# Sliding-window attention: the value matmuls split by key halves over two PSUM banks, with the query banks and output evacuation rearranged to suit

A Trainium2 kernel in raw Bass, reviewed for correctness before it was run.

## The reference

~~~python
import math
import jax
import jax.numpy as jnp
from jax import lax
import numpy as np
D_MODEL = 1024
BATCH = 1
SEQ = 512
DEPTH = 4
N_MIXERS = 3
N_HEADS = 16
HEAD_DIM = 64
Q_DIM = N_HEADS * HEAD_DIM
N_KV_HEADS = 4
GQA_GROUP = N_HEADS // N_KV_HEADS
WINDOW = 128
BLOCK = 128
GMLP_WIDTH = D_MODEL
GMLP_CHUNK = 128
GMLP_GROUPS = 8
GMLP_GROUP_DIM = GMLP_WIDTH // GMLP_GROUPS
KV_RANK = 128
IDX_HEADS = 8
IDX_DIM = 64
TOPK_MAX = 256
REL_BUCKETS = 32
REL_MAX_DIST = 128
D_FF = 2816
CONV_WIDTH = 3
EPS = 1e-6
SWA_IN = (N_HEADS + 2 * N_KV_HEADS) * HEAD_DIM
DSA_SPLITS = (Q_DIM, Q_DIM + KV_RANK, Q_DIM + KV_RANK + IDX_HEADS * IDX_DIM, Q_DIM + KV_RANK + IDX_HEADS * IDX_DIM + IDX_DIM)
DSA_IN = DSA_SPLITS[3] + IDX_HEADS
kernel_name = 'hybrid_swa_gmlp_dsa_convffn'
def rms_norm(x, g):
    xf = x.astype(jnp.float32)
    y = xf * lax.rsqrt(jnp.mean(xf * xf, axis=-1, keepdims=True) + EPS)
    return (y * g.astype(jnp.float32)).astype(x.dtype)
def layer_norm(x, g, b):
    xf = x.astype(jnp.float32)
    mu = jnp.mean(xf, axis=-1, keepdims=True)
    var = jnp.mean(jnp.square(xf - mu), axis=-1, keepdims=True)
    y = (xf - mu) * lax.rsqrt(var + EPS) * g.astype(jnp.float32) + b.astype(jnp.float32)
    return y.astype(x.dtype)
def rel_bucket(dist):
    max_exact = REL_BUCKETS // 2
    d = jnp.maximum(dist, 0)
    df = jnp.maximum(d, 1).astype(jnp.float32)
    large = max_exact + (jnp.log(df / max_exact) / math.log(REL_MAX_DIST / max_exact) * (REL_BUCKETS - max_exact)).astype(jnp.int32)
    large = jnp.minimum(large, REL_BUCKETS - 1)
    return jnp.where(d < max_exact, d, large)
def to_blocks(t):
    b, s = t.shape[:2]
    return jnp.moveaxis(t.reshape((b, s // BLOCK, BLOCK) + t.shape[2:]), 1, 0)
def from_blocks(t):
    nb, b = t.shape[:2]
    return jnp.moveaxis(t, 0, 1).reshape((b, nb * BLOCK) + t.shape[3:])
def swa_sink_attention(x, w_in, sinks, w_out, rel_bias):
    b, s, _ = x.shape
    nb = s // BLOCK
    q, k, v = jnp.split(x @ w_in, [Q_DIM, Q_DIM + N_KV_HEADS * HEAD_DIM], axis=-1)
    q = q.reshape(b, s, N_KV_HEADS, GQA_GROUP, HEAD_DIM)
    def with_prev(t):
        t = t.reshape(b, nb, BLOCK, N_KV_HEADS, HEAD_DIM)
        prev = jnp.pad(t, ((0, 0), (1, 0), (0, 0), (0, 0), (0, 0)))[:, :-1]
        return jnp.moveaxis(jnp.concatenate([prev, t], axis=2), 1, 0)
    kw, vw = with_prev(k), with_prev(v)
    q_pos = jnp.arange(BLOCK)[:, None] + BLOCK
    k_pos = jnp.arange(2 * BLOCK)[None, :]
    dist = q_pos - k_pos
    band = (dist >= 0) & (dist < WINDOW)
    first = (jnp.arange(nb) == 0)[:, None, None]
    mask = band[None] & ~(first & (k_pos < BLOCK)[None])
    bias = rel_bias[rel_bucket(dist)].astype(jnp.float32)
    bias = bias.reshape(BLOCK, 2 * BLOCK, N_KV_HEADS, GQA_GROUP).transpose(2, 3, 0, 1)
    sink = sinks.astype(jnp.float32).reshape(N_KV_HEADS, GQA_GROUP)[..., None, None]
    scale = HEAD_DIM ** -0.5
    def block_attn(args):
        qb, kb, vb, mb = args
        sc = jnp.einsum('bqkgd,bskd->bkgqs', qb, kb).astype(jnp.float32) * scale + bias
        sc = jnp.where(mb, sc, -jnp.inf)
        m = jnp.maximum(jnp.max(sc, axis=-1, keepdims=True), sink)
        p = jnp.exp(sc - m)
        p = p / (jnp.sum(p, axis=-1, keepdims=True) + jnp.exp(sink - m))
        return jnp.einsum('bkgqs,bskd->bqkgd', p.astype(vb.dtype), vb)
    o = lax.map(block_attn, (to_blocks(q), kw, vw, mask))
    return from_blocks(o).reshape(b, s, Q_DIM) @ w_out
def chunked_gmlp(x, w_in, ln_g, ln_b, w_s, b_s, w_out):
    b, s, _ = x.shape
    nc = s // GMLP_CHUNK
    u, v = jnp.split(jax.nn.gelu(x @ w_in), 2, axis=-1)
    v = layer_norm(v, ln_g, ln_b).reshape(b, nc, GMLP_CHUNK, GMLP_GROUPS, GMLP_GROUP_DIM)
    causal = jnp.tril(jnp.ones((GMLP_CHUNK, GMLP_CHUNK), dtype=bool))
    ws = jnp.where(causal, w_s, jnp.zeros_like(w_s))
    mixed = jnp.einsum('gts,bnsgc->bntgc', ws, v) + b_s.T[:, :, None]
    return (u * mixed.reshape(b, s, GMLP_WIDTH)) @ w_out
def dsa_attention(x, w_in, kv_norm_g, kidx_norm_g, w_uk, w_uv, w_out, rel_bias):
    b, s, _ = x.shape
    top_k = min(TOPK_MAX, s // 4)
    q, c_kv, q_idx, k_idx, w_idx = jnp.split(x @ w_in, list(DSA_SPLITS), axis=-1)
    q = q.reshape(b, s, N_HEADS, HEAD_DIM)
    c_kv = rms_norm(c_kv, kv_norm_g)
    q_abs = jnp.einsum('bshd,rhd->bshr', q, w_uk)
    q_idx = q_idx.reshape(b, s, IDX_HEADS, IDX_DIM)
    k_idx = rms_norm(k_idx, kidx_norm_g)
    w_idx = w_idx * (IDX_HEADS ** -0.5 * IDX_DIM ** -0.5)
    key_pos = jnp.arange(s)
    scale = HEAD_DIM ** -0.5
    def block(args):
        n, qa, qi, wi = args
        q_pos = n * BLOCK + jnp.arange(BLOCK)
        sc = jax.nn.relu(jnp.einsum('bqhd,bsd->bqhs', qi, k_idx))
        sc = jnp.einsum('bqh,bqhs->bqs', wi, sc).astype(jnp.float32)
        sc = jnp.where(key_pos[None, :] <= q_pos[:, None], sc, -jnp.inf)
        _, idx = lax.top_k(sc, top_k)
        c_sel = jax.vmap(lambda c, i: c[i])(c_kv, idx)
        dist = q_pos[None, :, None] - idx
        bias = jnp.moveaxis(rel_bias[rel_bucket(dist)], -1, 1).astype(jnp.float32)
        logits = jnp.einsum('bqhr,bqkr->bhqk', qa, c_sel).astype(jnp.float32) * scale + bias
        logits = jnp.where((dist >= 0)[:, None], logits, -jnp.inf)
        p = jax.nn.softmax(logits, axis=-1).astype(c_sel.dtype)
        return jnp.einsum('bhqk,bqkr->bqhr', p, c_sel)
    nb = s // BLOCK
    o_lat = from_blocks(lax.map(block, (jnp.arange(nb), to_blocks(q_abs), to_blocks(q_idx), to_blocks(w_idx))))
    o = jnp.einsum('bshr,rhd->bshd', o_lat, w_uv).reshape(b, s, Q_DIM)
    return o @ w_out
def conv_ffn(x, w_up, conv_w, conv_b, w_down):
    h = x @ w_up
    ch = h.shape[-1]
    h = lax.conv_general_dilated(h, conv_w[:, None, :], window_strides=(1,), padding=((CONV_WIDTH - 1, 0),), dimension_numbers=('NWC', 'WIO', 'NWC'), feature_group_count=ch) + conv_b
    gate, val = jnp.split(h, 2, axis=-1)
    return (jax.nn.silu(gate) * val) @ w_down
def setup_inputs(seed: int = 0) -> dict:
    key = jax.random.key(seed)
    ks = list(jax.random.split(key, 128))
    def nrm(shape, scale):
        return jax.random.normal(ks.pop(), shape, jnp.float32) * scale
    def gain(n):
        return 1.0 + nrm((n,), 0.02)
    inp = {}
    inp['x'] = nrm((BATCH, SEQ, D_MODEL), 1.0)
    inp['rel_bias'] = nrm((REL_BUCKETS, N_HEADS), 0.5)
    for i in range(DEPTH):
        p = 'l%d_' % i
        inp[p + 'norm_pre_mix'] = gain(D_MODEL)
        inp[p + 'norm_post_mix'] = gain(D_MODEL)
        kind = i % N_MIXERS
        if kind == 0:
            inp[p + 'attn_w_in'] = nrm((D_MODEL, SWA_IN), D_MODEL ** -0.5)
            inp[p + 'attn_sinks'] = nrm((N_HEADS,), 0.5)
            inp[p + 'attn_w_out'] = nrm((Q_DIM, D_MODEL), Q_DIM ** -0.5)
        elif kind == 1:
            inp[p + 'gmlp_w_in'] = nrm((D_MODEL, 2 * GMLP_WIDTH), D_MODEL ** -0.5)
            inp[p + 'gmlp_ln_g'] = gain(GMLP_WIDTH)
            inp[p + 'gmlp_ln_b'] = nrm((GMLP_WIDTH,), 0.02)
            inp[p + 'gmlp_w_s'] = nrm((GMLP_GROUPS, GMLP_CHUNK, GMLP_CHUNK), GMLP_CHUNK ** -0.5)
            inp[p + 'gmlp_b_s'] = 1.0 + nrm((GMLP_GROUPS, GMLP_CHUNK), 0.02)
            inp[p + 'gmlp_w_out'] = nrm((GMLP_WIDTH, D_MODEL), GMLP_WIDTH ** -0.5)
        else:
            inp[p + 'dsa_w_in'] = nrm((D_MODEL, DSA_IN), D_MODEL ** -0.5)
            inp[p + 'dsa_kv_norm'] = gain(KV_RANK)
            inp[p + 'dsa_kidx_norm'] = gain(IDX_DIM)
            inp[p + 'dsa_w_uk'] = nrm((KV_RANK, N_HEADS, HEAD_DIM), KV_RANK ** -0.5)
            inp[p + 'dsa_w_uv'] = nrm((KV_RANK, N_HEADS, HEAD_DIM), KV_RANK ** -0.5)
            inp[p + 'dsa_w_out'] = nrm((Q_DIM, D_MODEL), Q_DIM ** -0.5)
        inp[p + 'norm_pre_ffn'] = gain(D_MODEL)
        inp[p + 'norm_post_ffn'] = gain(D_MODEL)
        inp[p + 'ffn_w_up'] = nrm((D_MODEL, 2 * D_FF), D_MODEL ** -0.5)
        inp[p + 'ffn_conv_w'] = nrm((CONV_WIDTH, 2 * D_FF), CONV_WIDTH ** -0.5)
        inp[p + 'ffn_conv_b'] = nrm((2 * D_FF,), 0.02)
        inp[p + 'ffn_w_down'] = nrm((D_FF, D_MODEL), D_FF ** -0.5)
    return inp
def reference(x, rel_bias,
              l0_norm_pre_mix, l0_norm_post_mix, l0_attn_w_in, l0_attn_sinks, l0_attn_w_out,
              l0_norm_pre_ffn, l0_norm_post_ffn, l0_ffn_w_up, l0_ffn_conv_w, l0_ffn_conv_b, l0_ffn_w_down,
              l1_norm_pre_mix, l1_norm_post_mix, l1_gmlp_w_in, l1_gmlp_ln_g, l1_gmlp_ln_b, l1_gmlp_w_s, l1_gmlp_b_s, l1_gmlp_w_out,
              l1_norm_pre_ffn, l1_norm_post_ffn, l1_ffn_w_up, l1_ffn_conv_w, l1_ffn_conv_b, l1_ffn_w_down,
              l2_norm_pre_mix, l2_norm_post_mix, l2_dsa_w_in, l2_dsa_kv_norm, l2_dsa_kidx_norm, l2_dsa_w_uk, l2_dsa_w_uv, l2_dsa_w_out,
              l2_norm_pre_ffn, l2_norm_post_ffn, l2_ffn_w_up, l2_ffn_conv_w, l2_ffn_conv_b, l2_ffn_w_down,
              l3_norm_pre_mix, l3_norm_post_mix, l3_attn_w_in, l3_attn_sinks, l3_attn_w_out,
              l3_norm_pre_ffn, l3_norm_post_ffn, l3_ffn_w_up, l3_ffn_conv_w, l3_ffn_conv_b, l3_ffn_w_down):
    mixers = [
        (l0_attn_w_in, l0_attn_sinks, l0_attn_w_out),
        (l1_gmlp_w_in, l1_gmlp_ln_g, l1_gmlp_ln_b, l1_gmlp_w_s, l1_gmlp_b_s, l1_gmlp_w_out),
        (l2_dsa_w_in, l2_dsa_kv_norm, l2_dsa_kidx_norm, l2_dsa_w_uk, l2_dsa_w_uv, l2_dsa_w_out),
        (l3_attn_w_in, l3_attn_sinks, l3_attn_w_out),
    ]
    norms = [
        (l0_norm_pre_mix, l0_norm_post_mix, l0_norm_pre_ffn, l0_norm_post_ffn),
        (l1_norm_pre_mix, l1_norm_post_mix, l1_norm_pre_ffn, l1_norm_post_ffn),
        (l2_norm_pre_mix, l2_norm_post_mix, l2_norm_pre_ffn, l2_norm_post_ffn),
        (l3_norm_pre_mix, l3_norm_post_mix, l3_norm_pre_ffn, l3_norm_post_ffn),
    ]
    ffns = [
        (l0_ffn_w_up, l0_ffn_conv_w, l0_ffn_conv_b, l0_ffn_w_down),
        (l1_ffn_w_up, l1_ffn_conv_w, l1_ffn_conv_b, l1_ffn_w_down),
        (l2_ffn_w_up, l2_ffn_conv_w, l2_ffn_conv_b, l2_ffn_w_down),
        (l3_ffn_w_up, l3_ffn_conv_w, l3_ffn_conv_b, l3_ffn_w_down),
    ]
    for i in range(DEPTH):
        pre_mix, post_mix, pre_ffn, post_ffn = norms[i]
        h = rms_norm(x, pre_mix)
        kind = i % N_MIXERS
        if kind == 0:
            m = swa_sink_attention(h, *mixers[i], rel_bias)
        elif kind == 1:
            m = chunked_gmlp(h, *mixers[i])
        else:
            m = dsa_attention(h, *mixers[i], rel_bias)
        x = x + rms_norm(m, post_mix)
        x = x + rms_norm(conv_ffn(rms_norm(x, pre_ffn), *ffns[i]), post_ffn)
    return x
_drawn_inputs = setup_inputs
def setup_inputs(seed=0):
    import zlib
    import numpy as np
    out = dict(_drawn_inputs(seed))
    spreads = {}
    factors = {'l0_attn_sinks': 2.736,
     'l1_gmlp_ln_g': 3.302,
     'l1_gmlp_ln_b': 3.334,
     'l1_gmlp_b_s': 2.727,
     'l1_norm_post_ffn': 2.734,
     'l2_norm_post_mix': 5.353,
     'l2_dsa_kv_norm': 5.234,
     'l2_norm_pre_ffn': 5.07,
     'l2_norm_post_ffn': 7.042,
     'l2_ffn_conv_b': 4.846,
     'l3_norm_pre_mix': 6.759,
     'l3_norm_post_mix': 31.069,
     'l3_attn_sinks': 50.724,
     'l3_norm_pre_ffn': 22.154,
     'l3_norm_post_ffn': 42.908,
     'l3_ffn_conv_b': 21.685}
    for name, (base, spread) in spreads.items():
        noise = np.random.default_rng([zlib.crc32(name.encode()), seed]).standard_normal(out[name].shape)
        drawn = base * np.exp(spread * noise) if base else spread * noise
        out[name] = jnp.asarray(drawn.astype(out[name].dtype))
    for name, factor in factors.items():
        out[name] = (out[name] * factor).astype(out[name].dtype)
    return out
~~~

## The kernel before

This version passed the check below.

Parts that the change does not touch are left out, as marked.

~~~python
import math
from contextlib import ExitStack
import numpy as np
import concourse.bass as bass
from concourse import mybir
P = 128
D = 1024
SEQ = 512
DEPTH = 4
KT = D // P
TT = SEQ // P
HEADS = 16
HD = 64
KV_HEADS = 4
PAIRS = HEADS // 2
FF = 2816
FFT = FF // P
GROUPS = 8
IDX_HEADS = 8
TOPK = 128
BUCKETS = 32
MAX_DIST = 128
EPS = 1e-6
RING = 4
RAW = 4
AHEAD = RING
KINDS = [i % 3 for i in range(DEPTH)]
IN_SLABS = {0: 12, 1: 16, 2: 16}
OUT_SLABS = D // P
UP_SLABS = 2 * FFT
LAYER_SLABS = [IN_SLABS[k] + OUT_SLABS + UP_SLABS + FFT for k in KINDS]
BASE = [sum(LAYER_SLABS[:i]) for i in range(DEPTH)]
SLABS = sum(LAYER_SLABS)
UNITS = PAIRS * TT
DOUBLES = UNITS // 2
ATT = {0: 0, 2: 1, 3: 2}
MASKED = -1.0e30
FUTURE = -1.0e38
TAKEN = -3.0e38
REV = 384
# ... lines 41 to 52 left out
def build(nc, slabs, x_in, gains, conv, sinks, rel_bias, onehot, wsT, ln_g, ln_b, b_s, kv_g, kidx_g, out):
    f32, f32r, bf16 = mybir.dt.float32, mybir.dt.float32r, mybir.dt.bfloat16
    ALU = mybir.AluOpType
    ACT = mybir.ActivationFunctionType
    AX = mybir.AxisListType
    bias_dram = [nc.dram_tensor(f"bias_dram{t}", [P, HEADS, 2 * P], f32, kind="Internal").ap() for t in range(2)]
    bias_rows = nc.dram_tensor("bias_rows", [HEADS, 2 * REV], f32, kind="Internal").ap()
    with ExitStack() as ctx:
        def sb(name, shape, dt=f32):
            return ctx.enter_context(nc.sbuf_tensor(name, shape, dt))
        def sem(name):
            return ctx.enter_context(nc.semaphore(name))
# ... lines 65 to 102 left out
        ps = ctx.enter_context(nc.psum_tensor("ps", [P, 8, SEQ], f32))
# ... lines 104 to 148 left out
        at_exp = sem("at_exp")
        at_recip = sem("at_recip")
        at_norm = sem("at_norm")
        at_pT = sem("at_pT")
        at_pT_ev = [sem(f"at_pT_ev{i}") for i in range(2)]
        at_values = sem("at_values")
        at_o_ev = sem("at_o_ev")
        sw_scores = sem("sw_scores")
        sw_added = sem("sw_added")
        sw_sink = sem("sw_sink")
        sw_exp = sem("sw_exp")
        sw_recip = sem("sw_recip")
        sw_norm = sem("sw_norm")
        sw_pT = sem("sw_pT")
        sw_pT_ev = sem("sw_pT_ev")
        sw_merged = sem("sw_merged")
        sw_parted = sem("sw_parted")
        sw_values = sem("sw_values")
        sw_o_ev = sem("sw_o_ev")
        v_ev = sem("v_ev")
        bn1 = sem("bn1")
        bn2 = sem("bn2")
        bn_ms = sem("bn_ms")
        bn_rt = sem("bn_rt")
        bn_r = sem("bn_r")
        ln1 = sem("ln1")
        ln2 = sem("ln2")
        ln_done = sem("ln_done")
        ws_masked = sem("ws_masked")
        u_ev = sem("u_ev")
        mix_done = sem("mix_done")
        mix_b = sem("mix_b")
        mix_u = sem("mix_u")
        ix_ss = sem("ix_ss")
        ix_ms = sem("ix_ms")
        ix_rt = sem("ix_rt")
        ix_r = sem("ix_r")
# ... lines 186 to 201 left out
        K_AT, Q_AT, QI_AT, SC_AT, KI_AT = 8, 16, 0, 4, 7
        WS = act[:, 8:10, :].rearrange("p a (g t) -> p (a g) t", t=P)
        LNG = act[:, 10:12, :]
        LNB = act[:, 12:14, :]
        BS = act[:, 14:16, :].rearrange("p a (g t) -> p (a g) t", t=P)
        U_AT = 16
        EXTRA = 5
        AFTER_POOL = {}
# ... lines 210 to 212 left out
        EARLY = 4
        SQUARES = TT + 2 * TT * (2 * DEPTH - 1) + TT - 1
        EARLY_TILES = {}
# ... lines 216 to 228 left out
        def early_made(c):
            n = max(b for b in EARLY_TILES if b <= c)
            return EARLY * (passed(n) - 1) + c - n + 1
        def weight_pair(part, n):
            if early(n):
                b = max(b for b in EARLY_TILES if b <= n)
                start = SEQ * EARLY_TILES[b][(n - b) // 2] + 2 * D * part
                return flat_act_r[:, start:start + 2 * D].rearrange("p (s d) -> p s d", s=2)
            return (w_hi, w_lo)[part][:, n % RING:n % RING + 2, :]
        def weight(part, c):
            if early(c):
                n = max(b for b in EARLY_TILES if b <= c)
# ... lines 241 to 251 left out
        AT_OUT = 6
        AT_LAG, AT_VALUES_LAG = 3, 4
        AT_SET = 10 * P
        flat_act = act.rearrange("p a b -> p (a b)")
        AT_A_HI = {2 * c + 6: c for c in range(OUT_SLABS)}
        AT_A_LO = {2 * c + 7: c for c in range(OUT_SLABS)}
        AT_FILL = {DOUBLES: (0, (0, 1)), DOUBLES + 1: (0, (2, 3)), DOUBLES + 2: (1, (0, 1)), DOUBLES + 3: (1, (2, 3))}
        AT_LAST_QUERY = {0: range(0, 3), 1: range(3, 6), 2: range(6, KT)}
        def at_tiles(d):
            return ((3, 0), (2, 1))[d % 2]
        def at_places(flat, start, d, i):
            first, second = ((t + 1) * P for t in at_tiles(d))
            start, w = (start, first) if i == 0 else (start + 2 * first, second)
            return flat[:, start:start + 2 * w].rearrange("p (e c) -> p e c", e=2)
        def at_scored(d, i):
            return at_places(flat_act, AT_SET * (d % 3), d, i)
        def at_probs_T(d, i):
            return at_places(flat_work, AT_SET * (d % 3), d, i)
        IDX_STEPS = (TT - 1) * IDX_HEADS // 2
        IDX_FILL = {1: ((4, 2, 6),), 3: ((4, 6, 8), (5, 0, 2)), 5: ((5, 2, 4),), 8: ((5, 4, 8),)}
        mask = g_pre[:, 0:(TT - 1) * SEQ // 2].bitcast(bf16).rearrange("p (t c) -> p t c", c=SEQ)
        def idx_step(i):
            return i // (TT - 1), i % (TT - 1) + 1
        SW_Q, SW_OUT, SW_PT = 4, 6, 7
        keep_cur = same_tile[:, :].bitcast(mybir.dt.int32)
        def window(b):
            return [t for t in (b - 1, b) if t >= 0]
        def tiles_of(d):
            return 2 * (d % 2), 2 * (d % 2) + 1
        def width(b):
            return len(window(b)) * P
        def sw_pair(d):
            start = 4 * (P + 1) * (d % 4)
            return flat_work[:, start:start + 4 * (P + 1)].rearrange("p (b e c) -> p b e c", b=2, e=2)
        def sw_scored(d, i):
            return sw_pair(d)[:, i, :, :]
        def sw_own(d):
            start = 16 * (P + 1) + SEQ * (d % 3)
            return flat_work[:, start:start + SEQ].rearrange("p (b e c) -> p b e c", b=2, e=2)
        def sw_previous(d):
            return vbuf[:, d % 3, SEQ // 2:SEQ // 2 + SEQ].rearrange("p (b e c) -> p b e c", b=2, e=2)
        def sw_scores_of(d):
            bank = 2 * (d % 2)
            return ps[:, bank:bank + 2, :]
        def sw_outputs(c):
            if c < 2:
                return a_hi[:, c, :], a_lo[:, c, :]
            return h_hi[:, c - 2, :], h_lo[:, c - 2, :]
        block = ctx.enter_context(nc.Block())
        @block.sync
        def _(sp):
            def load_x(t):
                sp.dma_start(x[:, t, :], x_in[0, toks(t), :]).then_inc(x_loaded[t], 16)
            load_x(0)
            load_x(1)
            sp.dma_start(g_pre[:, :], gains[0].partition_broadcast(P)).then_inc(gains_in, 16)
            for r in range(RAW):
                sp.dma_start(raw[:, r, :], slabs[r]).then_inc(raw_in[r], 16)
            load_x(2)
            load_x(3)
            def ring(c, i=0):
                sp.wait_ge(lo_made, 4 * i + (made(c) - RAW))
                sp.dma_start(raw[:, c % RAW, :], slabs[4 * i + c]).then_inc(raw_in[c % RAW], 16)
            def ring_slabs(first, end):
                loops = (end - first) // RAW
                with sp.Fori(0, loops) as i:
# ... lines 318 to 360 left out
        def _(pool):
# ... lines 362 to 376 left out
            def swa_probs(L):
                s, a = ATT[L] // 2, ATT[L]
                D0 = DOUBLES * s
                def sink_columns(d):
                    m = d // 2
                    pool.tensor_copy(sw_pair(d)[:, :, :, P], nsink[:, s, 2 * m:2 * m + 2].unsqueeze(1).to_broadcast([P, 2, 2]))\
                        .then_inc(sw_sink, 1)
                def part(d):
                    first = 1 if d % 2 == 0 else 0
                    own, previous = (places[:, first:2, :, :].rearrange("p b e c -> p (b e) c")
                                     for places in (sw_own(d), sw_previous(d)))
                    pool.wait_ge(sw_pT_ev, D0 + d + 1)
                    if d >= 3:
                        pool.wait_ge(sw_values, D0 + d - 2)
                    pool.affine_select(out=previous, in_=own, compare_op=ALU.is_gt, fill=0.0, base=0,
                                       pattern=[[0, 2 * (2 - first)], [-1, P]], channel_multiplier=1).then_inc(sw_parted, 1)
                    pool.affine_select(out=own, in_=own, compare_op=ALU.is_ge, fill=0.0, base=0,
                                       pattern=[[0, 2 * (2 - first)], [1, P]], channel_multiplier=-1).then_inc(sw_parted, 1)
                pool.wait_ge(nsink_made, 1)
                pool.wait_ge(q_ev, PAIRS * a + 1)
                def normalise(d):
                    b = tiles_of(d)[0]
                    pool.wait_ge(sw_recip, D0 + d + 1)
                    probs = sw_pair(d)[:, :, :, 0:P]
                    pool.tensor_tensor(probs, probs, rden[:, b:b + 2, :].unsqueeze(3).to_broadcast([P, 2, 2, P]), ALU.mult)\
# ... lines 402 to 449 left out
        def _(sc):
# ... lines 451 to 480 left out
            def norms(k, n):
                post, pre = k > 0, k < 2 * DEPTH
                def root(places, source, column, done):
                    if squares[0]:
                        sc.wait_ge(squared, squares[0])
# ... lines 486 to 488 left out
                    sc.activation(rt[:, column:column + 1], ss[:, column:column + 1], ACT.Sqrt,
                                  bias=eps[:, 0:1], scale=1.0 / D).then_inc(done, 1)
                def root_post(t):
                    if t < TT - 1:
# ... lines 493 to 502 left out
                def hi(t):
                    sc.wait_ge(xn_T, TT * k + t + 1)
                    sc.activation(h_hi[:, :, toks(t)], ps[:, 2 * t:2 * t + 2, :].rearrange(
                        "p a (k t) -> p (a k) t", t=P), ACT.Copy).then_inc(h_hi_made, 1)
                def store(t):
                    sc.wait_ge(x_new, TT * (k - 1) + t + 1)
# ... lines 509 to 534 left out
                for stage, number in order:
                    stage(number)
                    if k == 0 and stage is split_hi and number == n:
                        sc.wait_ge(rows_mm, 1)
                        sc.activation(flat_act[0:HEADS, D:D + 2 * REV].rearrange("p (t c) -> p t c", t=2),
                                      ps[0:HEADS, 6:8, 0:REV], ACT.Copy).then_inc(rows_sb, 1)
                    if k == 0 and stage is hi and number == 0:
                        sc.wait_ge(rows_sb, 1)
# ... lines 543 to 545 left out
                if not pre:
                    last_tile()
            def down(n0, tiles, ready, r0, parts=0, first=False):
                def a_part(c, i=0):
                    sc.wait_ge(ready, 4 * i + (r0 + c + 1))
                    if c < tiles - 4 and not (isinstance(i, int) and 4 * i + c < 2):
                        sc.wait_ge(w_used, 4 * i + (n0 + c - 1))
                    sc.wait_ge(consts_in, 16 * EXTRA)
                    sc.activation(input_places(c, tiles)[0], act[:, 4 * i + c, :], ACT.Copy).then_inc(a_hi_made, 1)
                if first:
                    a_part(0)
# ... lines 557 to 577 left out
            def attention(L):
                n, a = BASE[L], ATT[L]
                nw = n + IN_SLABS[2]
                def evac_pT(d):
# ... lines 582 to 585 left out
                    if d >= 3:
                        sc.wait_ge(at_values, d - 2)
                    sc.activation(at_probs_T(d, 0), ps[:, 4:6, 0:w], ACT.Copy).then_inc(at_pT_ev[0], 1)
                def exps(d):
                    for i in range(2):
# ... lines 591 to 596 left out
                def a_part(c):
                    sc.wait_ge(at_o_ev, 2 * c + 2)
                    if c == 2:
                        sc.wait_ge(w_used, nw)
                    sc.activation(sw_outputs(c)[0], act[:, Q_AT + c, :], ACT.Copy).then_inc(a_hi_made, 1)
                for d in range(DOUBLES + AT_VALUES_LAG + 1):
                    if AT_LAG < d < DOUBLES + AT_LAG:
# ... lines 604 to 607 left out
                        exps(d)
                    if d == 1:
                        sc.wait_ge(w_used, nw)
                        sc.activation(act[:, Q_AT + PAIRS - 1, :], ps[:, 7, :], ACT.Copy, scale=HD ** -0.5).then_inc(q_ev, 1)
                        split_hi(n + 15 + AHEAD)
                    if d == DOUBLES - 1:
                        sc.dma_start(g_pre[:, :], gains[4 * L + 2].partition_broadcast(P)).then_inc(gains_in, 16)
                sc.wait_ge(at_pT, 2 * DOUBLES)
                for j in range(EARLY):
                    split_early(nw + OUT_SLABS + j)
                for c in range(4):
                    split_hi(nw + c + AHEAD)
                root_table()
            def swa_mix(L):
                n, s = BASE[L], ATT[L] // 2
                D0, nq, nw = DOUBLES * s, n + 4, n + 12
                def evac_q(m):
                    sc.wait_ge(w_used, nq + m + 1)
                    sc.activation(act[:, Q_AT + m, :], ps[:, SW_Q + m % 2, :], ACT.Copy, scale=HD ** -0.5).then_inc(q_ev, 1)
                def evac_pT(d):
                    sc.wait_ge(sw_pT, D0 + d + 1)
                    if d >= 3:
                        sc.wait_ge(sw_values, D0 + d - 2)
                    sc.activation(sw_own(d), ps[:, SW_PT, :].rearrange("p (b e c) -> p b e c", b=2, e=2), ACT.Copy)\
                      .then_inc(sw_pT_ev, 1)
                def exps(d):
                    sc.wait_ge(sw_sink, D0 + d + 1)
                    for i, b in enumerate(tiles_of(d)):
                        sc.wait_ge(sw_added, 2 * (D0 + d) + i + 1)
                        for e in range(2):
                            places = sw_scored(d, i)[:, e, :]
                            last = sc.activation(places, places, ACT.Exp, bias=negm[:, b, e:e + 1], scale=-1.0,
                                                 accum_out=den[:, b, e:e + 1])
                    last.then_inc(sw_exp, 1)
                def a_part(c):
                    sc.wait_ge(sw_o_ev, PAIRS * s + c + 1)
                    if c == 2:
                        sc.wait_ge(w_used, nw)
                    sc.activation(sw_outputs(c)[0], act[:, c, :], ACT.Copy).then_inc(a_hi_made, 1)
                for c in range(4):
                    split_hi(n + c + AHEAD)
                evac_q(0)
                split_hi(nq + AHEAD)
                exp_table()
                for m in range(PAIRS):
                    if m in (2, 3):
                        a_part(m - 2)
                    if m == PAIRS - 1:
                        a_part(2)
                        a_part(3)
                    for d in (2 * m, 2 * m + 1):
                        if m >= 1:
                            evac_pT(d - 2)
                        exps(d)
                    if m + 1 < PAIRS:
                        evac_q(m + 1)
                        split_hi(nq + m + 1 + AHEAD)
                a_part(4)
                a_part(5)
                evac_pT(DOUBLES - 2)
                a_part(6)
                evac_pT(DOUBLES - 1)
                a_part(7)
                for j in range(EARLY):
                    split_early(nw + OUT_SLABS + j)
                for c in range(4):
                    split_hi(nw + c + AHEAD)
                root_table()
            def gmlp_in(L):
                n = BASE[L]
                for p in range(4):
                    sc.wait_ge(w_used, n + 2 * p + 2)
                    b = 2 * (p % 2)
                    sc.activation(vbuf[:, :, 256 * p:256 * p + 256],
                                  ps[:, b:b + 2, :].rearrange("p a (t c) -> p (a t) c", c=256),
                                  ACT.Gelu_apprx_tanh).then_inc(v_ev, 1)
# ... lines 684 to 694 left out
            def dsa_in(L):
# ... lines 696 to 708 left out
                def evac_qi(m):
                    sc.wait_ge(w_used, n + 2 + m + 1)
                    sc.activation(act[:, QI_AT + m, :], ps[:, 2 + m, :], ACT.Copy).then_inc(qi_ev, 1)
                def relu(i):
                    w = (idx_step(i)[1] + 1) * P
# ... lines 714 to 720 left out
                for i in range(IDX_STEPS):
                    if i == 2:
                        sc.wait_ge(ix_T, 2)
                        sc.activation(a_hi[:, 0, :], ps[:, 6, :], ACT.Copy).then_inc(c_hi_made, 1)
                    if i == 4:
                        evac_qi(2)
# ... lines 727 to 731 left out
                def evac_q(m, used):
                    sc.wait_ge(w_used, used)
                    sc.activation(act[:, Q_AT + m, :], ps[:, 4 + m % 4, :], ACT.Copy, scale=HD ** -0.5).then_inc(q_ev, 1)
                    split_hi(used - 1 + AHEAD)
                evac_q(0, n + 7)
                for o in range(16):
# ... lines 738 to 741 left out
                    dst = act[:, K_AT + o, :] if o < 8 else vbuf[:, (o - 8) // 2, (o % 2) * SEQ:(o % 2 + 1) * SEQ]
                    sc.activation(dst, ps[:, o % 4, :], ACT.Copy).then_inc(kvp_ev, 1)
                    if o % 8 == 7:
                        split_hi(n + 7 + o // 8 + AHEAD)
                for m in range(1, PAIRS - 1):
                    evac_q(m, n + 9 + m)
            def ffn_up(L, n0):
                def pair(c, i=0):
                    par = c % 2
                    n = 4 * i + (n0 + 2 * c)
                    for e in range(2):
# ... lines 753 to 757 left out
                        sc.activation(work[:, par, e * SEQ:(e + 1) * SEQ], ps[:, 2 * par + e, :], ACT.Identity,
                                      bias=conv_sb[:, L, t, 3:4], scale=conv_sb[:, L, t, 2:3]).then_inc(tap2, 1)
                    split_hi(n0 + 2 * c + AHEAD, i)
                    sc.wait_ge(tap0, 4 * i + (UP_SLABS * L + 2 * c + 1))
# ... lines 762 to 808 left out
        def _(ve):
# ... lines 810 to 822 left out
            def norms(k, n):
# ... lines 824 to 852 left out
                def last_tile():
                    t = TT - 1
                    ve.wait_ge(squared, SQUARES + 1)
                    ve.tensor_scalar(ms[:, t:t + 1], ss[:, t:t + 1], 1.0 / D, EPS, ALU.mult, ALU.add).then_inc(tail_ms, 1)
                    ve.wait_ge(x_new, p0 + t)
                    for half in range(2):
# ... lines 859 to 864 left out
                    for half in range(2):
                        ve.wait_ge(tail_z, half + 1)
                        cols = slice(half * SEQ, (half + 1) * SEQ)
                        ve.scalar_tensor_tensor(x[:, t, cols], work[:, 0, cols], rinv[:, t:t + 1], x[:, t, cols],
                                                ALU.mult, ALU.add).then_inc(x_new, 1)
                if not post:
                    order = (norm, 0), (norm, 1), (split_lo, n), (lo, 0), (lo, 1), (split_lo, n + 1), (split_lo, n + 2), \
# ... lines 872 to 879 left out
                if not pre:
                    last_tile()
            def down(n0, tiles, a0, first=False):
                def a_part(c, i=0):
                    hi, lo = input_places(c, tiles)
# ... lines 885 to 907 left out
            def attention(L):
# ... lines 909 to 939 left out
                def evac_pT(d):
# ... lines 941 to 944 left out
                    ve.tensor_copy(at_probs_T(d, 1), ps[:, 7, 0:2 * w].rearrange("p (e c) -> p e c", e=2))\
                      .then_inc(at_pT_ev[1], 1)
                def evac_o(d):
                    tiles = slice(0, TT, 3) if d % 2 == 0 else slice(1, 3)
                    ve.wait_ge(at_values, d + 1)
                    ve.tensor_copy(act[:, Q_AT + d // 2, :].rearrange("p (t c) -> p t c", c=P)[:, tiles, :],
                                   ps[:, AT_OUT, :].rearrange("p (t c) -> p t c", c=P)[:, tiles, :]).then_inc(at_o_ev, 1)
                def a_part(c):
                    hi, lo = sw_outputs(c)
                    ve.wait_ge(a_hi_made, 30 * L + c + 1)
                    ve.tensor_tensor(lo, act[:, Q_AT + c, :], hi.bitcast(f32), ALU.subtract).then_inc(a_made, 1)
                ve.wait_ge(bias_ready, BIAS_READY[a])
                ve.wait_ge(mask_made, TT - 1)
# ... lines 958 to 978 left out
            def swa_mix(L):
# ... lines 980 to 982 left out
                def scored(d):
                    first = 1 if d % 2 == 0 else 0
                    ve.wait_ge(sw_scores, D0 + d + 1)
                    both = sw_scores_of(d)[:, :, 2 * P * first:].rearrange("p e (b w c) -> p e b w c", w=2, c=P)
                    ve.copy_predicated(both[:, :, :, 0, :],
                                       keep_cur.unsqueeze(1).unsqueeze(1).to_broadcast([P, 2, 2 - first, P]),
                                       both[:, :, :, 1, :]).then_inc(sw_merged, 1)
                    if d >= 4:
                        ve.wait_ge(sw_pT, D0 + d - 3)
                    for i, b in enumerate(tiles_of(d)):
                        if i == first:
                            ve.wait_ge(sw_merged, D0 + d + 1)
                        for e in range(2):
                            h = 2 * (d // 2) + e
                            last = ve.tensor_tensor_reduce(
                                sw_scored(d, i)[:, e, 0:P], sw_scores_of(d)[:, e, 2 * P * i:2 * P * i + P],
                                bias[:, h, P:2 * P] if b == 0 else bias[:, h, 0:P],
                                scale=-1.0, scalar=nsink[:, s, h:h + 1], op0=ALU.add, op1=ALU.min,
                                accum_out=negm[:, b, e:e + 1])
                        last.then_inc(sw_added, 1)
                def recip(d):
                    b = tiles_of(d)[0]
                    ve.wait_ge(sw_exp, D0 + d + 1)
                    if d >= 2:
                        ve.wait_ge(sw_norm, D0 + d - 1)
                    ve.reciprocal(rden[:, b:b + 2, :], den[:, b:b + 2, :]).then_inc(sw_recip, 1)
                def evac_o(m):
                    ve.wait_ge(sw_values, D0 + 2 * m + 2)
                    ve.tensor_copy(act[:, m, :], ps[:, SW_OUT, :]).then_inc(sw_o_ev, 1)
                def a_part(c):
                    hi, lo = sw_outputs(c)
                    ve.wait_ge(a_hi_made, 30 * L + c + 1)
                    ve.tensor_tensor(lo, act[:, c, :], hi.bitcast(f32), ALU.subtract).then_inc(a_made, 1)
                for g in range(2):
                    ve.wait_ge(w_used, n + g + 1)
                    for e in range(2):
                        for half in range(2):
                            last = ve.tensor_copy(act[HD * half:HD * half + HD, K_AT + 2 * g + e, :],
                                                  ps[HD * e:HD * e + HD, g, :])
                    split_lo(n + g + AHEAD)
                ve.wait_ge(w_used, n + 4)
                ve.tensor_copy(vbuf[:, :, 0:256], ps[:, 2:4, :].rearrange("p a (t c) -> p (a t) c", c=256))\
                  .then_inc(kv_ready, 1)
                if L == 0:
                    ve.wait_ge(consts_in, 16 * EXTRA)
                    ve.tensor_scalar(nsink[:, :, :], sink_sb[:, :, :], -1.0, None, ALU.mult).then_inc(nsink_made, 1)
                split_lo(n + 2 + AHEAD)
                split_lo(n + 3 + AHEAD)
                split_lo(nq + AHEAD)
                ve.wait_ge(nsink_made, 1)
                ve.wait_ge(bias_ready, BIAS_READY[a])
                for m in range(PAIRS):
                    scored(2 * m)
                    if m == PAIRS - 1:
                        split_lo(nq + m + AHEAD)
                        a_part(2)
                        a_part(3)
                    scored(2 * m + 1)
                    recip(2 * m)
                    if m in (2, 3):
                        a_part(m - 2)
                    if 1 <= m < PAIRS - 1:
                        split_lo(nq + m + AHEAD)
                    recip(2 * m + 1)
                    if m >= 1:
                        evac_o(m - 1)
                a_part(4)
                a_part(5)
                a_part(6)
                evac_o(PAIRS - 1)
                a_part(7)
                for j in range(EARLY):
                    split_early(nw + OUT_SLABS + j)
                for c in range(4):
                    split_lo(nw + c + AHEAD)
            def gmlp_in(L):
                n = BASE[L]
                for p in range(4):
                    split_lo(n + 2 * p + AHEAD)
                    split_lo(n + 2 * p + 1 + AHEAD)
                ve.wait_ge(v_ev, 4)
                for t in range(TT):
                    for q in range(2):
                        last = ve.bn_stats(bnst[:, t, q, :], vbuf[:, t, q * SEQ:(q + 1) * SEQ])
# ... lines 1067 to 1071 left out
                ve.wait_ge(bn2, 1)
                ve.tensor_scalar(ms[:, 8:8 + TT], bnag[:, :, 1], 1.0, EPS, ALU.mult, ALU.add).then_inc(bn_ms, 1)
                ve.wait_ge(bn_rt, 1)
                ve.reciprocal(rinv[:, 8:8 + TT], rt[:, 8:8 + TT]).then_inc(bn_r, 1)
# ... lines 1076 to 1082 left out
                for t in range(TT):
                    ve.wait_ge(ln1, t + 1)
                    ve.tensor_tensor(two(vbuf[:, t, :]), two(vbuf[:, t, :]), LNG, ALU.mult).then_inc(ln2, 1)
                split_lo(n + 10 + AHEAD)
                for t in range(TT):
                    ve.wait_ge(ln2, t + 1)
                    ve.tensor_tensor(two(vbuf[:, t, :]), two(vbuf[:, t, :]), LNB, ALU.add).then_inc(ln_done, 1)
                split_lo(n + 11 + AHEAD)
                for g in range(GROUPS):
                    tmp = work[:, 0, SEQ * (g % 2):SEQ * (g % 2) + SEQ]
                    ve.wait_ge(mix_done, g + 1)
                    ve.tensor_tensor(tmp.rearrange("p (n t) -> p n t", t=P),
                                     ps[:, 4 + g % 4, :].rearrange("p (n t) -> p n t", t=P),
                                     BS[:, g:g + 1, :].to_broadcast([P, TT, P]), ALU.add).then_inc(mix_b, 1)
                    ve.wait_ge(mix_b, g + 1)
                    ve.wait_ge(u_ev, g + 1)
# ... lines 1099 to 1105 left out
            def dsa_in(L):
# ... lines 1107 to 1113 left out
                ve.tensor_scalar(ms[:, 8:12], ss[:, 8:12], 1.0 / P, EPS, ALU.mult, ALU.add)
                ve.tensor_scalar(ms[:, 12:16], ss[:, 12:16], 1.0 / HD, EPS, ALU.mult, ALU.add).then_inc(ix_ms, 1)
                ve.tensor_scalar(wi[:, :, :], pin[:, :, P + HD:P + HD + IDX_HEADS],
                                 IDX_HEADS ** -0.5 * HD ** -0.5, None, ALU.mult)
# ... lines 1118 to 1164 left out
            def ffn_up(L, n0):
                def pair(c, i=0):
                    par = c % 2
                    u0 = 4 * i + (UP_SLABS * L + 2 * c)
                    for tap, done, before, sh in ((1, tap1, tap2, 1), (0, tap0, tap1, 2)):
                        for e in range(2):
# ... lines 1171 to 1173 left out
                            ve.scalar_tensor_tensor(y, ps[:, 2 * par + e, 0:SEQ - sh], conv_sb[:, L, t, tap:tap + 1], y,
                                                    ALU.mult, ALU.add).then_inc(done, 1)
                    split_lo(n0 + 2 * c + AHEAD, i)
                    ve.wait_ge(silu_done, 2 * i + (FFT * L + c + 1))
# ... lines 1178 to 1207 left out
        def _(pe):
# ... lines 1209 to 1369 left out
            def attention(L, k):
                n, a = BASE[L], ATT[L]
                nw = n + IN_SLABS[2]
                def scores(d):
                    m = d // 2
                    pe.wait_ge(q_ev, PAIRS * a + m + 1)
                    if d < 2:
                        pe.wait_ge(mask_made, 1 if d == 0 else TT - 1)
# ... lines 1378 to 1393 left out
                def transposes_of(d):
                    for i, b in enumerate(at_tiles(d)):
                        w = (b + 1) * P
                        if d == 0 and i == 1:
                            pe.wait_ge(q_ev, PAIRS * (a + 1))
                        pe.wait_ge(at_norm, 2 * d + i + 1)
                        if d >= 1:
# ... lines 1401 to 1417 left out
                for d in range(DOUBLES + AT_VALUES_LAG):
                    if AT_LAG <= d < DOUBLES + AT_LAG:
                        transposes_of(d - AT_LAG)
                    if d == 0:
                        pe.wait_ge(q_ev, PAIRS * a + 4)
                    if d in AT_LAST_QUERY:
                        forward(n + 15, 0, 7, AT_LAST_QUERY[d])
# ... lines 1425 to 1442 left out
            def swa_mix(L, k):
# ... lines 1444 to 1446 left out
                def scores(d):
# ... lines 1448 to 1450 left out
                    if d % 2 == 0:
                        pe.wait_ge(q_ev, PAIRS * a + m + 1)
                    if d >= 2:
                        pe.wait_ge(sw_added, 2 * (D0 + d - 1))
                    for i, b in enumerate(tiles_of(d)):
                        t0, w = window(b)[0], width(b)
# ... lines 1457 to 1466 left out
                def transposes_of(d):
                    pe.wait_ge(sw_norm, D0 + d + 1)
                    if d >= 1:
                        pe.wait_ge(sw_pT_ev, D0 + d)
                    for i, b in enumerate(tiles_of(d)):
                        for e in range(2):
                            last = pe.transpose(ps[:, SW_PT, (2 * i + e) * P:(2 * i + e + 1) * P],
                                                sw_scored(d, i)[:, e, 0:P], ident[:, :])
                    last.then_inc(sw_pT, 1)
                def values(m):
                    g = m // 2
                    if m >= 1:
                        pe.wait_ge(sw_o_ev, PAIRS * s + m)
                    for d in (2 * m, 2 * m + 1):
                        pe.wait_ge(sw_parted, 2 * (D0 + d + 1))
                        for i, b in enumerate(tiles_of(d)):
                            for t in window(b):
                                probs = sw_own(d) if t == b else sw_previous(d)
                                for e in range(2):
                                    last = pe.matmul(ps[HD * e:HD * e + HD, SW_OUT, toks(b)],
                                                     vbuf[:, t, HD * g:HD * g + HD], probs[:, i, e, :],
                                                     start=t == window(b)[0], stop=t == b)
                        last.then_inc(sw_values, 1)
                def block_of(c, t):
                    return out_block(nw, c, t)
                def arrived(c):
                    out_arrived(L, nw, c)
                def queries(m, part):
                    if part[0] == 0 and m >= 2:
                        pe.wait_ge(q_ev, PAIRS * a + m - 1)
                    forward(nq + m, 0, SW_Q + m % 2, part)
                begin, rest = range(2), range(2, KT)
                second, last = range(2, 4), range(4, KT)
                queries(0, range(KT))
                queries(1, begin)
                for m in range(PAIRS):
                    scores(2 * m)
                    scores(2 * m + 1)
                    if m >= 1:
                        transposes_of(2 * m - 2)
                        if m == 1:
                            queries(2, second)
                        elif m + 1 < PAIRS:
                            queries(m + 1, begin)
                        else:
                            pe.wait_ge(q_ev, PAIRS * (a + 1))
                            arrived(0)
                            block_of(0, 2)
                        transposes_of(2 * m - 1)
                    if m == 0:
                        queries(1, rest)
                        queries(2, begin)
                    elif m == 1:
                        queries(2, last)
                    elif m + 1 < PAIRS:
                        queries(m + 1, rest)
                    else:
                        for c in range(1, 4):
                            arrived(c)
                            block_of(c, 2)
                    if m >= 1:
                        values(m - 1)
                transposes_of(DOUBLES - 2)
                pe.wait_ge(sw_added, 2 * DOUBLES * (s + 1))
                block_of(0, 0)
                block_of(1, 0)
                transposes_of(DOUBLES - 1)
                block_of(2, 0)
                block_of(3, 0)
                block_of(0, 1)
                block_of(1, 1)
                values(PAIRS - 1)
                block_of(2, 1)
                block_of(3, 1)
                pe.wait_ge(sw_pT_ev, DOUBLES * (s + 1))
                pe.wait_ge(sw_o_ev, PAIRS * (s + 1))
                for c in range(4):
                    block_of(c, 3).then_inc(w_used, 1)
                out_rest(L, nw, k)
# ... lines 1546 to 1568 left out
            def dsa_in(L):
                n, a = BASE[L], ATT[L]
                def small_transposes(part):
                    pe.wait_ge(ix_n, 2 - part)
                    for t in range(TT):
                        last = pe.transpose(ps[:, 6 + part, toks(t)],
# ... lines 1575 to 1617 left out
                for m in range(1, PAIRS - 1):
                    if m == 1:
                        pe.wait_ge(qi_ev, IDX_HEADS // 2)
                    if m >= 4:
                        pe.wait_ge(q_ev, PAIRS * a + m - 3)
                    forward(n + 8 + m, 0, 4 + m % 4)
            def ffn_up(L, n0):
# ... lines 1625 to 1663 left out
BIAS_READY = [1, 2, 3]
def lay_out(inputs):
    def forward(w):
        n = w.shape[1] // P
        return list(w.reshape(KT, P, n, P).transpose(2, 1, 0, 3).reshape(n, P, D))
# ... lines 1669 to 1706 left out
def kernel(**inputs):
# ... lines 1708 to 1711 left out
    args = [nc.dram_tensor(n, a.shape, mybir.dt.from_np(a.dtype), kind="ExternalInput").ap() for n, a in arrays.items()]
    out = nc.dram_tensor("out", (1, SEQ, D), mybir.dt.float32, kind="ExternalOutput").ap()
# ... lines 1714 to 1717 left out
~~~

## The change

For the first six head pairs of the sliding-window mixer, each value product is split into two 64-key halves. They run as separate row tiles of the PE array, one into `SW_OUT` and one into a new bank `SW_OUT_LAST`, and the triangular structure of the masks lets the second matmuls cover only 64 queries. ScalarE copies the second bank into `act`, and VectorE adds the first bank to it. Bank 5 is freed by sending every query projection except the second to bank 4. VectorE's evacuation moves one pair later so that it does not stall on the new copy.

~~~diff
--- before.py
+++ after.py
@@ -163,8 +163,9 @@
         sw_pT_ev = sem("sw_pT_ev")
         sw_merged = sem("sw_merged")
         sw_parted = sem("sw_parted")
         sw_values = sem("sw_values")
+        sw_last_ev = sem("sw_last_ev")
         sw_o_ev = sem("sw_o_ev")
         v_ev = sem("v_ev")
         bn1 = sem("bn1")
         bn2 = sem("bn2")
@@ -271,9 +272,10 @@
         IDX_FILL = {1: ((4, 2, 6),), 3: ((4, 6, 8), (5, 0, 2)), 5: ((5, 2, 4),), 8: ((5, 4, 8),)}
         mask = g_pre[:, 0:(TT - 1) * SEQ // 2].bitcast(bf16).rearrange("p (t c) -> p t c", c=SEQ)
         def idx_step(i):
             return i // (TT - 1), i % (TT - 1) + 1
-        SW_Q, SW_OUT, SW_PT = 4, 6, 7
+        SW_Q, SW_OUT, SW_OUT_LAST, SW_PT = 4, 6, 5, 7
+        SW_SPLIT = PAIRS - 2
         keep_cur = same_tile[:, :].bitcast(mybir.dt.int32)
         def window(b):
             return [t for t in (b - 1, b) if t >= 0]
         def tiles_of(d):
@@ -292,8 +294,10 @@
             return vbuf[:, d % 3, SEQ // 2:SEQ // 2 + SEQ].rearrange("p (b e c) -> p b e c", b=2, e=2)
         def sw_scores_of(d):
             bank = 2 * (d % 2)
             return ps[:, bank:bank + 2, :]
+        def sw_query_bank(m):
+            return SW_Q + (m == 1)
         def sw_outputs(c):
             if c < 2:
                 return a_hi[:, c, :], a_lo[:, c, :]
             return h_hi[:, c - 2, :], h_lo[:, c - 2, :]
@@ -622,9 +626,9 @@
                 n, s = BASE[L], ATT[L] // 2
                 D0, nq, nw = DOUBLES * s, n + 4, n + 12
                 def evac_q(m):
                     sc.wait_ge(w_used, nq + m + 1)
-                    sc.activation(act[:, Q_AT + m, :], ps[:, SW_Q + m % 2, :], ACT.Copy, scale=HD ** -0.5).then_inc(q_ev, 1)
+                    sc.activation(act[:, Q_AT + m, :], ps[:, sw_query_bank(m), :], ACT.Copy, scale=HD ** -0.5).then_inc(q_ev, 1)
                 def evac_pT(d):
                     sc.wait_ge(sw_pT, D0 + d + 1)
                     if d >= 3:
                         sc.wait_ge(sw_values, D0 + d - 2)
@@ -643,26 +647,31 @@
                     sc.wait_ge(sw_o_ev, PAIRS * s + c + 1)
                     if c == 2:
                         sc.wait_ge(w_used, nw)
                     sc.activation(sw_outputs(c)[0], act[:, c, :], ACT.Copy).then_inc(a_hi_made, 1)
+                def evac_last(m):
+                    sc.wait_ge(sw_values, D0 + 2 * m + 2)
+                    sc.activation(act[:, m, :], ps[:, SW_OUT_LAST, :], ACT.Copy).then_inc(sw_last_ev, 1)
                 for c in range(4):
                     split_hi(n + c + AHEAD)
                 evac_q(0)
                 split_hi(nq + AHEAD)
                 exp_table()
                 for m in range(PAIRS):
-                    if m in (2, 3):
-                        a_part(m - 2)
                     if m == PAIRS - 1:
                         a_part(2)
                         a_part(3)
                     for d in (2 * m, 2 * m + 1):
                         if m >= 1:
                             evac_pT(d - 2)
                         exps(d)
+                        if d in (4, 6):
+                            a_part(m - 2)
                     if m + 1 < PAIRS:
                         evac_q(m + 1)
                         split_hi(nq + m + 1 + AHEAD)
+                    if 1 <= m <= SW_SPLIT:
+                        evac_last(m - 1)
                 a_part(4)
                 a_part(5)
                 evac_pT(DOUBLES - 2)
                 a_part(6)
@@ -1007,9 +1016,13 @@
                         ve.wait_ge(sw_norm, D0 + d - 1)
                     ve.reciprocal(rden[:, b:b + 2, :], den[:, b:b + 2, :]).then_inc(sw_recip, 1)
                 def evac_o(m):
                     ve.wait_ge(sw_values, D0 + 2 * m + 2)
-                    ve.tensor_copy(act[:, m, :], ps[:, SW_OUT, :]).then_inc(sw_o_ev, 1)
+                    if m < SW_SPLIT:
+                        ve.wait_ge(sw_last_ev, SW_SPLIT * s + m + 1)
+                        ve.tensor_tensor(act[:, m, :], act[:, m, :], ps[:, SW_OUT, :], ALU.add).then_inc(sw_o_ev, 1)
+                    else:
+                        ve.tensor_copy(act[:, m, :], ps[:, SW_OUT, :]).then_inc(sw_o_ev, 1)
                 def a_part(c):
                     hi, lo = sw_outputs(c)
                     ve.wait_ge(a_hi_made, 30 * L + c + 1)
                     ve.tensor_tensor(lo, act[:, c, :], hi.bitcast(f32), ALU.subtract).then_inc(a_made, 1)
@@ -1032,8 +1045,10 @@
                 ve.wait_ge(nsink_made, 1)
                 ve.wait_ge(bias_ready, BIAS_READY[a])
                 for m in range(PAIRS):
                     scored(2 * m)
+                    if m >= 2:
+                        evac_o(m - 2)
                     if m == PAIRS - 1:
                         split_lo(nq + m + AHEAD)
                         a_part(2)
                         a_part(3)
@@ -1043,10 +1058,9 @@
                         a_part(m - 2)
                     if 1 <= m < PAIRS - 1:
                         split_lo(nq + m + AHEAD)
                     recip(2 * m + 1)
-                    if m >= 1:
-                        evac_o(m - 1)
+                evac_o(PAIRS - 2)
                 a_part(4)
                 a_part(5)
                 a_part(6)
                 evac_o(PAIRS - 1)
@@ -1486,16 +1500,38 @@
                                     last = pe.matmul(ps[HD * e:HD * e + HD, SW_OUT, toks(b)],
                                                      vbuf[:, t, HD * g:HD * g + HD], probs[:, i, e, :],
                                                      start=t == window(b)[0], stop=t == b)
                         last.then_inc(sw_values, 1)
+                def values_by_halves(m):
+                    g = m // 2
+                    first, last = (slice(HD * half, HD * half + HD) for half in range(2))
+                    if m >= 1:
+                        pe.wait_ge(sw_o_ev, PAIRS * s + m)
+                    for d in (2 * m, 2 * m + 1):
+                        pe.wait_ge(sw_parted, 2 * (D0 + d + 1))
+                        for i, b in enumerate(tiles_of(d)):
+                            own, previous = sw_own(d)[:, i], sw_previous(d)[:, i]
+                            for wide, narrow in ((True, False), (False, True)) if b else ((True, False),):
+                                for half, (keys, bank) in enumerate(((first, SW_OUT), (last, SW_OUT_LAST))):
+                                    if b == 0 or wide == (half == 0):
+                                        t, probs = b, own
+                                    else:
+                                        t, probs = b - 1, previous
+                                    queries_of = slice(0, P) if wide else (first, last)[half]
+                                    for e in range(2):
+                                        done = pe.matmul(
+                                            ps[HD * e:HD * e + HD, bank, b * P + queries_of.start:b * P + queries_of.stop],
+                                            vbuf[keys, t, HD * g:HD * g + HD], probs[keys, e, queries_of],
+                                            start=wide, stop=not wide or b == 0)
+                        done.then_inc(sw_values, 1)
                 def block_of(c, t):
                     return out_block(nw, c, t)
                 def arrived(c):
                     out_arrived(L, nw, c)
                 def queries(m, part):
                     if part[0] == 0 and m >= 2:
-                        pe.wait_ge(q_ev, PAIRS * a + m - 1)
-                    forward(nq + m, 0, SW_Q + m % 2, part)
+                        pe.wait_ge(q_ev, PAIRS * a + (1 if m == 2 else m))
+                    forward(nq + m, 0, sw_query_bank(m), part)
                 begin, rest = range(2), range(2, KT)
                 second, last = range(2, 4), range(4, KT)
                 queries(0, range(KT))
                 queries(1, begin)
@@ -1523,9 +1559,11 @@
                     else:
                         for c in range(1, 4):
                             arrived(c)
                             block_of(c, 2)
-                    if m >= 1:
+                    if 1 <= m <= SW_SPLIT:
+                        values_by_halves(m - 1)
+                    elif m > SW_SPLIT:
                         values(m - 1)
                 transposes_of(DOUBLES - 2)
                 pe.wait_ge(sw_added, 2 * DOUBLES * (s + 1))
                 block_of(0, 0)
~~~

## The check

The check is the build for the chip, then a run in the instruction-level simulator with its race detector on. The run must end, and the outputs must be finite and agree with the reference within bounds. The ways it can end:

A. it passes
B. a data race: two accesses to the same memory (SBUF, PSUM or DRAM) that nothing orders, a PSUM bank conflict among them
C. a semaphore race: a wait that different increments can meet, or an increment or clear that is not ordered with a wait and can change what the wait sees
D. deadlock or hang: instructions wait on each other for ever, whether the build finds the cycle, the simulator stops, or the run times out
E. NaN or inf turns up in an output or on the way
F. wrong values: finite, but they differ from the reference by more than the check allows
G. a read of memory that was never written or still holds another tile's data, or an access out of bounds
H. the build refuses the kernel: no space, an operand or instruction that the hardware rules do not allow, or a check of the builder such as low-precision accumulation
I. the chip stops the program with an error

## The review, before the run

**Masks and coverage: safe.** `part` keeps key ≤ query in the own block and key > query in the previous one.
- Keys 0–63 need the own block for all queries and the previous block only for queries 0–63.
- Keys 64–127 need the previous block for all queries and the own block only for queries 64–127.
- `wide == (half == 0)` and `(first, last)[half]` select exactly these pieces.
- For `b == 0` both halves take the own block at full width, so every column of both banks is written.

**Accumulation bits: safe.** For each bank and `e`, the order is wide with start, narrow without start, then the next tile. A later start clears bits only for finished groups. Each row half keeps its own bank, so two row tiles never write the same bank. The stop flag covers only 64 of the 128 columns; the Trainium skill's PSUM page says that flag has no observable effect.

**Shapes: safe.** `vbuf[keys, ...]` and `probs[keys, ...]` start at the same partition, 0 or 64. The output starts at `HD * e`.

**Query bank 4: safe.** `queries(2)` waits for one evacuation and `queries(m)` for m, so the previous occupant has been read. Bank 5 passes from query 1 to `values_by_halves(0)` after `scores(2)` has waited for `PAIRS * a + 2`.

**Counts: safe.** `sw_last_ev` rises six per layer, matching `SW_SPLIT * s + m + 1`. `sw_values` still rises once per d and `sw_o_ev` once per pair.

**Reuse of the two output banks among the split pairs: safe.** `values_by_halves(m)` waits for `sw_o_ev` at m. `evac_o(m-1)` raises it after waiting for `sw_last_ev`, so both banks have been read.

**`act[:, m, :]`: safe.** ScalarE writes it, VectorE adds after `sw_last_ev`, and ScalarE's `a_part` reads after `sw_o_ev`.

**Deadlock: none found.** In trip m, `values_by_halves(m-1)` needs `evac_o(m-2)`. That follows `scored(2m)` on VectorE and needs `evac_last(m-2)` from ScalarE's trip m-1. `a_part(0)` and `a_part(1)`, moved after `exps(4)` and `exps(6)`, have their `evac_o` available.

**Bank 5 passing to the output projection: not closed.** `block_of(c, 2)` fills banks 4 and 5. `norms` reads tile t from `ps[:, 2 * t:2 * t + 2, :]`, and at that point the other six banks hold scores, values and transposes. Its guard is unchanged: `pe.wait_ge(q_ev, PAIRS * (a + 1))`. That was enough when only queries used banks 4 and 5. Now `values_by_halves(5)` fills bank 5 in PE's trip 6, and `evac_last(5)` reads it.

ScalarE's trip 6 runs `evac_pT(10)`, `exps(12)`, `evac_pT(11)`, `exps(13)`, `evac_q(7)`, `split_hi`, `evac_last(5)`. The final `q_ev` increment therefore comes before that read and says nothing about it.

The other waits that PE passes before `block_of(0, 2)` in trip 7:
- `scores(14)` and `scores(15)` need `sw_added` for d = 12 and 13. VectorE by then has waited only for `evac_last(4)`, in `evac_o(4)`.
- `transposes_of(12)` needs `sw_norm` D0+13, which rests on `exps(12)`, and `sw_pT_ev` D0+12, which is `evac_pT(11)`. Both precede `evac_last(5)`.
- `arrived(0)` should need only the first output part and weight slab, made several trips earlier; its body is not shown.

The first PE wait that covers the read is `arrived(2)`: `a_part(2)` on VectorE follows `evac_o(5)`. `values(6)` covers it too. Both come after `block_of(0, 2)` has begun overwriting bank 5. So a PE write and a ScalarE read of the same bank are unordered, in both sliding-window layers. Timing may usually keep them apart, but a detector that follows semaphores should report it. A wait for `sw_last_ev >= SW_SPLIT * (s + 1)` before `block_of(0, 2)` would close it.

This handover deserves the least trust.

Chances: A 0.15, B 0.74, C 0.02, D 0.03, E 0.01, F 0.02, G 0.01, H 0.01, I 0.01.

Forecast: B.

## The result

The version failed with a data race.

~~~text
PsumBankConflict: PSUM bank conflict (core 0): PE WRITE(ps) and the earlier Activation READ(ps) both use PSUM bank 5, partitions 0-31, and nothing orders them: the earlier instruction is Activation instruction #121 and engine PE is only synchronized with Activation instructions through #119. Two engines may not access one 2048-byte PSUM bank within the same 32-partition quadrant at the same time, reads included and whether or not their bytes overlap (here partitions 0-127 on Activation and 0-127 on PE): the bank is one single-ported RAM per partition and the hardware does not arbitrate. On trn2 the NEFF runs to completion and NRT reports TRAINIUM_NC_ERROR_TYPE_PSUM_COLLISION (NRT_EXEC_COMPLETED_WITH_ERR, code 1004), a colliding read can return corrupted data and a colliding Activation or DVE write is mostly dropped; measured for every pairing of a PE write, an Activation read or write and a DVE read or write in one block, clean across quadrants and across banks. Order the two with a semaphore wait, or put them on different banks. (neuron-cc's scheduler fences such pairs, in a pass concourse does not run; Tile serializes the accesses to each PSUM bank.)
Prior Instruction I-1177 : ACT Activation wait:S[sw_values]>=12 out=[dt.float32@act_set+2560:[[12288, 128], [1, 512]]] in=[dt.float32@ps_set+2560:[[4096, 128], [1, 512]], 0, 1, 0] func=ActivationFunctionType.Copy  update:S[sw_last_ev]++1
Current Instruction I-7420 :  PE Matmult out=[dt.float32@ps_set+2560:[[4096, 128], [1, 512]]] in=[dt.float32r@w_hi_set+512:[[4096, 128], [1, 512]], dt.float32r@a_hi_set+256:[[1024, 128], [1, 128]]] start_tensor_calc=True stop_tensor_calc=False tile_size=(128, 128) tile_position=(0, 0) 
~~~

## The repair

A later version passed the same check. Against the failing version:

~~~diff
--- before.py
+++ after.py
@@ -1540,18 +1540,19 @@
                     scores(2 * m + 1)
                     if m >= 1:
                         transposes_of(2 * m - 2)
                         if m == 1:
                             queries(2, second)
                         elif m + 1 < PAIRS:
                             queries(m + 1, begin)
                         else:
                             pe.wait_ge(q_ev, PAIRS * (a + 1))
+                            pe.wait_ge(sw_last_ev, SW_SPLIT * (s + 1))
                             arrived(0)
                             block_of(0, 2)
                         transposes_of(2 * m - 1)
                     if m == 0:
                         queries(1, rest)
                         queries(2, begin)
                     elif m == 1:
                         queries(2, last)
                     elif m + 1 < PAIRS:
~~~

## Why

The fault is a bank handover whose guard was not changed when the bank gained a second reader. Before the change, in this mixer's loop, banks 4 and 5 held only query projections until `block_of(0, 2)`. Their last readers were `evac_q(6)` and `evac_q(7)`, and both raise `q_ev`. In PE's trip 7, `pe.wait_ge(q_ev, PAIRS * (a + 1))` was therefore enough before `block_of(0, 2)` reused the two banks for the output projection.

After the change, `sw_query_bank` leaves bank 5 with only query 1, and `SW_OUT_LAST` is 5. The last reader of bank 5 before the output projection is now `evac_last(5)`, which raises `sw_last_ev`. PE does not wait for that semaphore anywhere.

The tool's two instructions can be identified by arithmetic.
- The earlier one waits `S[sw_values]>=12`, which is `D0 + 2 * m + 2` with D0 = 0 and m = 5. It writes `act_set+2560`, which is 5 × 512, and reads `ps_set+2560`, which is bank 5. It is `evac_last(5)` in the first sliding-window layer.
- The current one writes all 512 columns of bank 5 and reads 128 columns from `a_hi_set+256`. That is part 0, token tile 2, so it is the bank 5 half of `block_of(0, 2)`.

ScalarE's trip 6 ends with `evac_q(7)`, `split_hi`, `evac_last(5)`. The tool counts the read as Activation instruction #121 and PE as synchronized through #119. That fits a wait on the last `q_ev` at #119 with one `split_hi` instruction at #120. The body of `split_hi` is not shown, so the numbering is an inference, but the order of the three is in the code.

The other printed waits that PE passes before `block_of(0, 2)` do not help. `scores(15)` needs `sw_added` at 28, reached by `scored(13)`; VectorE has by then waited only for `evac_last(4)`, in `evac_o(4)`. `transposes_of(12)` needs `normalise(12)`, which rests on `exps(12)`, and `evac_pT(11)`. Both of these precede `evac_last(5)` on ScalarE. `evac_o(5)`, which does wait for it, comes after `scored(14)` on VectorE, and the first printed PE wait for its `sw_o_ev` is in `values(6)`, after the `block_of(c, 2)` calls.

The repair is one line: `pe.wait_ge(sw_last_ev, SW_SPLIT * (s + 1))` before `arrived(0)` and `block_of(0, 2)`. `evac_last` runs six times per layer, for m − 1 = 0 to 5, so the value 6 (12 in the second such layer) means that `evac_last(5)` has completed. Only ScalarE raises the semaphore, in program order.

This is a cure, because the read now completes before the write can start. It adds no cycle: `evac_last(5)` needs `values_by_halves(5)`, which PE issues in trip 6, ahead of the new wait in trip 7. The old `q_ev` wait stays in place, but bank 4 does not rest on it alone: `evac_q(7)` comes before `evac_last(5)` in ScalarE's program, and `scores(14)` waits for the same `q_ev` value. The repair shown has no other line, and the repaired version passed.

The failing run stopped in the first layer. That the second sliding-window layer had the same gap follows from the shared code and was not seen in that run. How close in time the two accesses come is also not settled.

## On a chip

It could do harm on a chip: the Trainium skill's PSUM page says that a TensorE write and a ScalarE read of one bank and quadrant at the same time are not arbitrated, end in status 1004 and mostly return wrong data. If the write came wholly first, by the code `evac_last(5)` would copy output-projection sums in place of pair 5's second half. Whether the timing on a chip would bring the two together is shown nowhere.

## The review in hindsight

The forecast was right, in letter, place and instruction pair. The deciding step was to ask, for bank 5, which instruction reads it last and which semaphore that instruction raises, then to list ScalarE's trip 6 in order: "The final `q_ev` increment therefore comes before that read and says nothing about it." Walking PE's remaining waits one by one closed the indirect routes that the printed code shows, and the proposed wait is the line of the repair.

One flaw: it states as fact that "The first PE wait that covers the read is `arrived(2)`". The body behind `arrived` is left out, and the printed code has an earlier covering wait: `transposes_of(13)` waits for `sw_pT_ev` at D0+13, which `evac_pT(12)` raises in ScalarE's trip 7, after `evac_last(5)`. That wait too comes after `block_of(0, 2)`, so the conclusion does not depend on the point.

## What to carry to other kernels

When a PSUM bank is given a new tenant, list its last reader before every later reuse and check that the guard there covers that read: a wait on the semaphore that this reader raises, or on one that a later compute instruction of its engine raises. An unchanged wait in unchanged code can become too weak, because the increment it counts may now come earlier in the same engine's program than the new read. Check indirect routes too: a wait through another engine helps only if that engine's increment is itself ordered after the read, directly or through further waits.
